# A change to a kernel

A Trainium2 kernel in Tile. Each change is traced through the code before it is run; then its result is given, and at the end why.

## The inputs

From the reference program:

~~~python
D_MODEL = 1024
BATCH = 1
SEQ = 2048
DEPTH = 1
N_MEM = 256
RMS_EPS = 1e-6
RG_HEADS = 8
RG_HEAD_DIM = 64
RG_W = RG_HEADS * RG_HEAD_DIM
CONV_WIDTH = 4
LRU_C = 8.0
DA_HEADS = 4
DA_HEAD_DIM = 64
DA_V_DIM = 2 * DA_HEAD_DIM
DA_W = DA_HEADS * DA_V_DIM
LAYER_INDEX = 1
LAMBDA_INIT = 0.8 - 0.6 * math.exp(-0.3 * (LAYER_INDEX - 1))
Q_BLOCK = 128
XA_HEADS = 4
XA_HEAD_DIM = 128
XA_W = XA_HEADS * XA_HEAD_DIM
D_MIX = RG_W + DA_W + XA_W
IN_SPLITS = [RG_W, RG_W,
             DA_HEADS * 2 * DA_HEAD_DIM, DA_HEADS * 2 * DA_HEAD_DIM,
             DA_W, DA_W,
             XA_W, XA_W]
D_IN = sum(IN_SPLITS)
kernel_name = "hymba_style_rglru_diffattn_memxattn_layer"
_first_inputs = setup_inputs
_narrow_inputs = setup_inputs
~~~

The reference program's inputs, by name, type and shape:

~~~text
x: float32 [1, 2048, 1024]
mem: float32 [1, 256, 1024]
g_pre: float32 [1024]
g_mem: float32 [1024]
w_in: float32 [1024, 4096]
w_mem_kv: float32 [1024, 1024]
conv_w: float32 [4, 512]
conv_b: float32 [512]
w_rg_a: float32 [8, 64, 64]
b_rg_a: float32 [512]
w_rg_x: float32 [8, 64, 64]
b_rg_x: float32 [512]
lru_lambda: float32 [512]
lambda_q1: float32 [64]
lambda_k1: float32 [64]
lambda_q2: float32 [64]
lambda_k2: float32 [64]
g_subln: float32 [128]
w_out: float32 [1536, 1024]
g_post: float32 [1024]
~~~

## The kernel

This version passes the check below.

~~~python
import math
from contextlib import ExitStack
import concourse.bass as bass
import concourse.tile as tile
from concourse import mybir
from concourse._compat import with_exitstack
from concourse.masks import make_identity
F32 = mybir.dt.float32
F32R = mybir.dt.float32r
AF = mybir.ActivationFunctionType
ALU = mybir.AluOpType
AX = mybir.AxisListType
D = 1024
SEQ = 2048
KB = D // 128
CH = 512
NCH = SEQ // CH
NT = SEQ // 128
NMEM = 256
EPS = 1e-6
LAMBDA_INIT = 0.8 - 0.6 * math.exp(-0.3 * 0.0)
XA_SCALE = 128.0 ** -0.5
DA_SCALE = 0.125
NEG = -1e30
PACE = ((3.08, 5.93, 2.17), (2.8, 6.45, 2.2), (2.22, 8.21, 2.08))
S_GAP, SS_WAIT = 1.2, 6.25
XT_GAP, X1W = 1, 3.17
SQ0, SQ1, SQ_GAP = 0.1, 1.12, 1.39
RGW, XAW, XAT = 1.94, 1.77, 6.23
PRIO, PRS, PRX, PRN, PRM, PRR = 1000, 500, 500, 60, 261, -200
N_E = 12
PAIRS = (
    [("qk", h, (8 + h, 12 + h)) for h in (0, 1)]
    + [("v", 0, (16, 17)), ("g", 0, (20, 21))]
    + [("qk", h, (8 + h, 12 + h)) for h in (2, 3)]
    + [("v", 1, (18, 19)), ("g", 1, (22, 23))]
    + [("xa", h, (28 + h, 24 + h)) for h in range(4)]
    + [("rg", b, (b, 4 + b)) for b in range(4)]
)
ORDER_B = (0, 12, 2, 13, 1, 14, 3, 15, 4, 8, 6, 9, 7, 10, 11, 5)
MEM_PAIRS = [(0, 1), (2, 3), (4, 5), (6, 7)]
V_GPRE, V_GMEM, V_CW = 0, 8, 16
V_CB, V_BA, V_BX, V_LRU, V_SUB, V_N = 16, 20, 24, 28, 32, 49
@with_exitstack
def hybrid_layer(
    ctx: ExitStack,
    tc: tile.TileContext,
    x: bass.AP,
    mem: bass.AP,
    w_in: bass.AP,
    w_mem: bass.AP,
    w_out: bass.AP,
    w_rg: bass.AP,
    vecs: bass.AP,
    lams: bass.AP,
    g_post: bass.AP,
    out: bass.AP,
):
    nc = tc.nc
    PS = bass.MemoryType.PSUM
    const = ctx.enter_context(tc.tile_pool(name="const", bufs=1))
    tiny = ctx.enter_context(tc.tile_pool(name="tiny", bufs=3))
    big = ctx.enter_context(tc.tile_pool(name="big", bufs=6))
    pe = ctx.enter_context(tc.tile_pool(name="pe", bufs=N_E))
    pw = ctx.enter_context(tc.tile_pool(name="pw", bufs=6))
    p4 = ctx.enter_context(tc.tile_pool(name="p4", bufs=7))
    praw = ctx.enter_context(tc.tile_pool(name="praw", bufs=3))
    pt_p = ctx.enter_context(tc.tile_pool(name="pt", bufs=2))
    p2 = ctx.enter_context(tc.tile_pool(name="p2", bufs=9))
    psM = ctx.enter_context(tc.tile_pool(name="psM", bufs=2, space=PS))
    psS = ctx.enter_context(tc.tile_pool(name="psS", bufs=3, space=PS))
    psO = ctx.enter_context(tc.tile_pool(name="psO", bufs=1, space=PS))
    psT = ctx.enter_context(tc.tile_pool(name="psT", bufs=2, space=PS))
    dr = ctx.enter_context(tc.tile_pool(name="dr", bufs=1, space=bass.MemoryType.DRAM))
    def f4(name, shape=(128, 1024), dt=F32, pool=p4):
        return pool.tile(list(shape), dt, tag="f4", name=name)
    def f2(name, shape=(128, 516), dt=F32, pool=p2):
        return pool.tile(list(shape), dt, tag="f2", name=name)
    def bigt(name, shape, dt=F32R):
        return big.tile(list(shape), dt, tag="big", name=name)
    def ps_m(name, shape=(128, 512)):
        return psM.tile(list(shape), F32, tag="M", name=name)
    def ps_s(name, shape=(128, 512)):
        return psS.tile(list(shape), F32, tag="S", name=name)
    def ps_o(name, shape=(128, 512)):
        return psO.tile(list(shape), F32, tag="O", name=name)
    def ps_t(name, shape=(128, 512)):
        return psT.tile(list(shape), F32, tag="T", name=name)
    def asf(ap):
        return ap.bitcast(F32)
    QD = [[dr.tile([2, 3, 64, CH], F32, name=f"QD{h}{c}") for c in range(NCH)] for h in range(4)]
    KD = [[dr.tile([2, 2, 64, CH], F32, name=f"KD{h}{c}") for c in range(NCH)] for h in range(4)]
    VD = [[dr.tile([128, 2, 4, 128], F32, name=f"VD{h}{c}") for c in range(NCH)] for h in range(4)]
    GD = [[dr.tile([128, CH], F32, name=f"GD{h}{c}") for c in range(NCH)] for h in range(4)]
    KMD = dr.tile([4, 128, 1024], F32, name="KMD")
    YD = [[dr.tile([4, 128, 4, 128], F32, name=f"YD{g}{c}") for c in range(NCH)] for g in range(3)]
    ident = const.tile([128, 128], F32, name="ident")
    ones_r = const.tile([128, 128], F32R, name="ones_r")
    cmask = const.tile([128, 128], F32, name="cmask")
    vec = const.tile([128, V_CW], F32, name="vec")
    vec2 = const.tile([128, V_N - V_CW], F32, name="vec2")
    lam_in = f2("lam_in", (128, 4, 64))
    lam_s = f2("lam_s", (128, 2, 64))
    sp = const.tile([128, 6, 4], F32, name="sp")
    nlam = const.tile([128, 1], F32, name="nlam")
    epsb = const.tile([128, 1], F32, name="epsb")
    nsp8 = const.tile([128, 4], F32, name="nsp8")
    nsp16 = const.tile([128, 4], F32, name="nsp16")
    gsub = const.tile([128, 1], F32, name="gsub")
    tinyb = const.tile([128, 1], F32, name="tinyb")
    nbias = const.tile([128, 8], F32, name="nbias")
    carry = const.tile([128, 4], F32, name="carry")
    halo = const.tile([128, 4, 3], F32, name="halo")
    def setup():
        nc.scalar.preload_act_table_set("natural_log_exp_and_others")
        nc.scalar.dma_start(vec, vecs[:, 0:V_CW])
        make_identity(nc, ident)
        nc.gpsimd.memset(cmask, 0.0)
        nc.gpsimd.affine_select(
            out=cmask, in_=cmask, pattern=[[-1, 128]], compare_op=ALU.is_ge,
            fill=NEG, base=0, channel_multiplier=1)
        nc.vector.memset(epsb, EPS)
        nc.vector.memset(tinyb, 1e-37)
        nc.vector.tensor_scalar(ones_r, ident, 0.0, 1.0, op0=ALU.mult, op1=ALU.add)
    def setup2():
        nc.sync.dma_start(lam_in, lams.unsqueeze(0).to_broadcast([128, 4, 64]))
        nc.sync.dma_start(vec2, vecs[:, V_CW:V_N])
        s = lam_s
        d = sp[:, 0, 0:2]
        lv = lam_in.rearrange("p (a b) d -> p a b d", b=2)
        nc.vector.tensor_mul(s, lv[:, :, 0, :], lv[:, :, 1, :])
        nc.vector.tensor_reduce(out=d, in_=s, op=ALU.add, axis=AX.X)
        nc.scalar.activation(d, d, AF.Exp)
        nc.vector.tensor_sub(nlam, d[:, 1:2], d[:, 0:1])
        nc.vector.tensor_scalar_add(nlam, nlam, -LAMBDA_INIT)
        L = vec2[:, V_LRU:V_LRU + 4]
        neg, ab, z, s1, s2, acc = (sp[:, i, :] for i in range(6))
        nc.vector.tensor_scalar_mul(neg, L, -1.0)
        nc.vector.tensor_max(ab, L, neg)
        nc.scalar.activation(z, ab, AF.Exp, scale=-1.0)
        nc.vector.tensor_scalar_add(s1, z, 2.0)
        nc.vector.reciprocal(s1, s1)
        nc.vector.tensor_mul(s1, s1, z)
        nc.vector.tensor_mul(s2, s1, s1)
        nc.vector.memset(acc, 2.0 / 15)
        for n in (13, 11, 9, 7, 5, 3, 1):
            nc.vector.tensor_mul(acc, acc, s2)
            nc.vector.tensor_scalar_add(acc, acc, 2.0 / n)
        nc.vector.tensor_mul(acc, acc, s1)
        nc.vector.tensor_scalar_max(neg, neg, 0.0)
        nc.vector.tensor_add(acc, acc, neg)
        nc.vector.tensor_scalar_mul(nsp8, acc, -8.0)
        nc.vector.tensor_scalar_mul(nsp16, acc, -16.0)
        nc.vector.tensor_scalar_mul(nbias, vec2[:, V_BA:V_BA + 8], -1.0)
        nc.vector.tensor_scalar_mul(gsub, vec2[:, V_SUB:V_SUB + 1], 1.0 - LAMBDA_INIT)
    now = [0.0]
    streams = []
    def mm(o, w, xx, start, stop):
        nc.tensor.matmul(o, w, xx, start=start, stop=stop)
        now[0] += max(o.free_size(), 256) / 2400.0
    def transpose(o, i):
        nc.tensor.transpose(o, i, ident)
        now[0] += 0.109
    def spawn(gen, delay=0.0):
        streams.append([now[0] + delay, gen])
    def store(fn, delay):
        def go():
            fn()
            return
            yield
        spawn(go(), delay)
    def pump():
        busy = True
        while busy:
            busy = False
            for st in list(streams):
                if st[0] <= now[0]:
                    d = next(st[1], None)
                    if d is None:
                        streams.remove(st)
                    else:
                        st[0] = now[0] + d
                    busy = True
    def drain(cond=None):
        pump()
        while streams and not (cond is not None and cond()):
            now[0] = max(now[0], min(st[0] for st in streams))
            pump()
    def split_weight(raw, hi, lo, eng=nc.gpsimd):
        nc.scalar.copy(hi, raw)
        eng.tensor_sub(lo, raw, asf(hi))
    def mm3(o, wh, wl, xh, xl, first, last):
        mm(o, wh, xh, first, False)
        mm(o, wl, xh, False, False)
        mm(o, wh, xl, False, last)
    def rsqrt_mean(r, ss, n, eng=nc.gpsimd):
        v = tiny.tile(list(r.shape), F32, tag="rsv", name="rsv")
        t = tiny.tile(list(r.shape), F32, tag="rst", name="rst")
        eng.tensor_scalar(v, ss, 1.0 / n, EPS, op0=ALU.mult, op1=ALU.add)
        nc.scalar.activation(r, v, AF.Ln)
        nc.scalar.activation(r, r, AF.Exp, scale=-0.5)
        eng.tensor_mul(t, r, r)
        eng.tensor_mul(t, t, v)
        eng.tensor_scalar(t, t, -0.5, 1.5, op0=ALU.mult, op1=ALU.add)
        eng.tensor_mul(r, r, t)
    def sigmoid(o, z, nb=0.0):
        nc.scalar.activation(o, z, AF.Exp, scale=-1.0, bias=nb)
        nc.scalar.activation(o, o, AF.Ln, bias=1.0)
        nc.scalar.activation(o, o, AF.Exp, scale=-1.0)
    def norm_rows(tiles, eng=nc.gpsimd):
        for _ in norm_steps(tiles, 0.0, eng):
            pass
    def norm_steps(tiles, gap, eng=nc.gpsimd):
        n = len(tiles)
        ss = tiny.tile([128, n, 2], F32, tag="ss", name="ss")
        for i, row in enumerate(tiles):
            for j, p in enumerate(row):
                junk = f2("junk", (128, 512))
                nc.scalar.activation(junk, p, AF.Square, accum_out=ss[:, i, j:j + 1])
                yield gap
        r = tiny.tile([128, n], F32, tag="rs", name="rs")
        with tc.high_priority(offset=2000):
            eng.tensor_add(r, ss[:, :, 0], ss[:, :, 1])
            rsqrt_mean(r, r, D, eng)
            for i, row in enumerate(tiles):
                for p in row:
                    nc.vector.tensor_scalar_mul(p, p, r[:, i:i + 1])
    def transpose_norm(tiles, dst, gcol):
        n = len(tiles)
        per = 4 // n
        for k0 in range(0, KB, per):
            t = ps_t("xt", (128, per, n, 128))
            for kb in range(k0, k0 + per):
                for i in range(n):
                    transpose(t[:, kb - k0, i, :], tiles[i][kb // 4][:, (kb % 4) * 128:(kb % 4) * 128 + 128])
            with tc.high_priority(offset=2000):
                for kb in range(k0, k0 + per):
                    tf = t[:, kb - k0].rearrange("p a b -> p (a b)")
                    g = vec[:, gcol + kb:gcol + kb + 1]
                    nc.scalar.activation(dst[0][:, kb, :], tf, AF.Copy, scale=g)
                    nc.vector.scalar_tensor_tensor(dst[1][:, kb, :], tf, g, asf(dst[0][:, kb, :]),
                                                   op0=ALU.mult, op1=ALU.subtract)
            yield XT_GAP
    wsrc = [w_mem[i] for i in range(16)] + [w_in[4 * p + i] for p in (*range(16), *ORDER_B) for i in range(4)]
    wraw, wcv = {}, {}
    def w_load(*ids):
        for i in ids:
            if i < len(wsrc):
                wraw[i] = praw.tile([128, 512], F32, tag="raw", name="wraw")
                nc.sync.dma_start(wraw[i], wsrc[i])
    def w_conv(*ids, eng=nc.gpsimd):
        for i in ids:
            if i < len(wsrc):
                w = wcv[i] = f4("wp", (128, 2, 2, 256), F32R, pw)
                split_weight(wraw.pop(i), w[:, 0].rearrange("p a b -> p (a b)"),
                             w[:, 1].rearrange("p a b -> p (a b)"), eng)
                if i >= 16:
                    w_load(i + 3)
                elif i % 2 and i < 9:
                    w_pair(i + 7)
    def w_pair(i):
        t = f4("wraw2", (128, 2, 512))
        nc.sync.dma_start(t, w_mem[i:i + 2].rearrange("i p c -> p i c"))
        wraw[i], wraw[i + 1] = t[:, 0, :], t[:, 1, :]
    def load_rows(src, n, name):
        ts = []
        for i in range(n):
            row = [f2(name, (128, 512), pool=pe) for _ in range(2)]
            for j in range(2):
                nc.sync.dma_start(row[j], src[i * 128:(i + 1) * 128, j * 512:(j + 1) * 512])
            ts.append(row)
        return ts
    def new_hnT(c):
        hnT[c] = [bigt(f"hnT{c}{l}", (128, KB, CH)) for l in range(2)]
    def prep_x(c, rows, wait=6.0):
        if wait:
            yield from norm_steps(rows, SQ1 if c else SQ0)
            yield wait
        new_hnT(c)
        yield from transpose_norm(rows, hnT[c], V_GPRE)
        ready.add(c)
    hnT = {}
    ready = set()
    stored = set()
    setup()
    mrows = load_rows(mem, 2, "memx")
    w_pair(0)
    w_pair(2)
    xr0 = load_rows(x, 4, "xrow")
    w_pair(4)
    w_pair(6)
    xb = bigt("xrows", (128, 4, 2, 512), F32)
    xr1 = [[xb[:, i, j, :] for j in range(2)] for i in range(4)]
    mT = bigt("memT", (128, 2, KB, NMEM))
    memT = [mT[:, 0], mT[:, 1]]
    norm_rows(mrows, nc.vector)
    for _ in transpose_norm(mrows, memT, V_GMEM):
        pass
    w_conv(0, 1, 2, 3)
    kmh = f4("kmh", (128, 4, NMEM), F32R)
    kml = f4("kml", (128, 4, NMEM), F32R)
    spawn(prep_x(0, xr0))
    store(setup2, 90.0)
    def store_km(i, ts):
        for j, t in enumerate(ts):
            nc.sync.dma_start(KMD[i + j], asf(t).rearrange("p a b -> p (a b)"))
    for p in range(4):
        i0 = 4 * p
        if p == 2:
            vmh = f4("vmh", (128, 2, 512), F32R)
            vml = f4("vml", (128, 2, 512), F32R)
            w_load(16, 17, 18)
            for i in range(4):
                nc.sync.dma_start(xb[:, i].rearrange("p a b -> p (a b)"), x[CH + i * 128:CH + (i + 1) * 128, :])
            spawn(prep_x(1, xr1, X1W))
        for half in range(2):
            o = ps_m("kv", (128, 256))
            for kb in range(KB):
                w = wcv[i0 + kb // 2]
                if p < 2:
                    cs = slice(half * 128, half * 128 + 128)
                    mm3(o, w[:, 0, kb % 2, cs], w[:, 1, kb % 2, cs],
                        memT[0][:, kb, :], memT[1][:, kb, :], kb == 0, kb == KB - 1)
                else:
                    tk = slice(half * 128, half * 128 + 128)
                    mm3(o, memT[0][:, kb, tk], memT[1][:, kb, tk], w[:, 0, kb % 2, :], w[:, 1, kb % 2, :],
                        kb == 0, kb == KB - 1)
                if half == 1 and kb in (1, 3):
                    w_conv(i0 + 6 + kb // 2)
                pump()
            if p < 2:
                hi, lo = kmh[:, 2 * p + half, :], kml[:, 2 * p + half, :]
            else:
                cs = slice((p - 2) * 256, (p - 2) * 256 + 256)
                hi, lo = vmh[:, half, cs], vml[:, half, cs]
            nc.scalar.copy(hi, o)
            nc.vector.tensor_sub(lo, o, asf(hi))
            if half == 0:
                w_conv(i0 + 4, i0 + 5)
            elif p % 2:
                store(lambda i=p - 1, ts=(kmh, kml) if p == 1 else (vmh, vml): store_km(i, ts), 4.0)
    state = {}
    def ev_qk(h, c, which, o):
        t = f4("qkhl", (128, 2, CH), F32R)
        if which == 0:
            nc.scalar.activation(t[:, 0], o, AF.Copy, scale=DA_SCALE)
            nc.vector.scalar_tensor_tensor(t[:, 1], o, DA_SCALE, asf(t[:, 0]), op0=ALU.mult, op1=ALU.subtract)
        else:
            nc.scalar.copy(t[:, 0], o)
            nc.vector.tensor_sub(t[:, 1], o, asf(t[:, 0]))
        def st():
            for k in range(2):
                rows = asf(t[k * 64:(k + 1) * 64])
                dst = (QD, KD)[which][h][c][k]
                nc.sync.dma_start(dst[0:2].rearrange("l r t -> r l t"), rows)
                if which == 0:
                    nc.sync.dma_start(dst[2], rows[:, 0, :])
        store(st, 3.0)
    def ev_v(hp, c, half, o):
        t = f4("vhl", (128, 2, 2, 2, 128), F32R)
        ov = o.rearrange("p (t h d) -> p h t d", t=2, h=2)
        for hh in range(2):
            nc.scalar.copy(t[:, 0, hh], ov[:, hh])
            nc.vector.tensor_sub(t[:, 1, hh], ov[:, hh], asf(t[:, 0, hh]))
        def st():
            for hh in range(2):
                nc.sync.dma_start(VD[2 * hp + hh][c][:, :, 2 * half:2 * half + 2, :], asf(t[:, :, hh]))
        store(st, 3.0)
    def ev_g(hp, c, half, o):
        t = f2("gs", (128, CH))
        sigmoid(t, o)
        nc.vector.tensor_mul(t, o, t)
        store(lambda: nc.sync.dma_start(GD[2 * hp + half][c], t), 4.0)
    def store_y(g, k, c, y):
        nc.sync.dma_start(YD[g][c][:, :, k, :].rearrange("t p k -> p t k"),
                          y.rearrange("p (t k) -> p t k", k=128))
    def load_km():
        for i, n in enumerate(("kmh", "kml", "vmh", "vml")):
            t = state[n] = f4(n, (128, 4, 256) if i < 2 else (128, 2, 512), F32R)
            nc.sync.dma_start(asf(t).rearrange("p a b -> p (a b)"), KMD[i])
    def ev_xa(h, c, which, o):
        if which == 0:
            sg = f2("xag", (128, CH))
            sigmoid(sg, o)
            nc.vector.tensor_mul(sg, o, sg)
            state["xag"] = sg
            return
        sg = state.pop("xag")
        q = f4("xaq", (128, 2, CH), F32R)
        nc.scalar.copy(q[:, 0], o)
        nc.vector.tensor_sub(q[:, 1], o, asf(q[:, 0]))
        state["xa_live"] = state.get("xa_live", 0) + 1
        spawn(xa_steps(h, c, q, sg), XAW)
    def xa_steps(h, c, q, sg):
        kmh, kml, vmh, vml = (state[n] for n in ("kmh", "kml", "vmh", "vml"))
        P = f4("xap", (128, 4, 256))
        nm = tiny.tile([128, 4], F32, tag="xam", name="xam")
        l = tiny.tile([128, 4], F32, tag="xal", name="xal")
        for j in range(2):
            s = ps_s("xas", (128, 2, 256))
            for b in range(2):
                i = 2 * j + b
                ts = slice(i * 128, i * 128 + 128)
                mm3(s[:, b, :], q[:, 0, ts], q[:, 1, ts], kmh[:, h, :], kml[:, h, :], True, True)
            js = slice(2 * j, 2 * j + 2)
            with tc.high_priority(offset=PRX):
                nc.vector.tensor_reduce(out=nm[:, js], in_=s, op=ALU.max, axis=AX.X)
                nc.vector.tensor_scalar_mul(nm[:, js], nm[:, js], -XA_SCALE)
                for b in range(2):
                    i = 2 * j + b
                    nc.scalar.activation(P[:, i, :], s[:, b, :], AF.Exp, scale=XA_SCALE,
                                         bias=nm[:, i:i + 1], accum_out=l[:, i:i + 1])
        nc.vector.reciprocal(l, l)
        for i in range(4):
            nc.gpsimd.tensor_scalar(P[:, i, :], P[:, i, :], l[:, i:i + 1], 1.0, op0=ALU.mult, op1=ALU.mult)
        yield XAT
        o = None
        es = slice(h * 128, h * 128 + 128)
        for m in range(2):
            t = ps_t("xat")
            for i in range(4):
                transpose(t[:, i * 128:(i + 1) * 128], P[:, i, m * 128:(m + 1) * 128])
            hl = f4("xapt", (128, 2, CH), F32R)
            hi, lo = hl[:, 0, :], hl[:, 1, :]
            with tc.high_priority(offset=PRX):
                nc.scalar.copy(hi, t)
                nc.vector.tensor_sub(lo, t, asf(hi))
            yield 2.0
            if o is None:
                o = ps_s("xao")
            mm3(o, vmh[:, m, es], vml[:, m, es], hi, lo, m == 0, m == 1)
        nc.vector.tensor_mul(sg, o, sg)
        store(lambda: store_y(2, h, c, sg), 3.0)
        state["xa_live"] -= 1
    def rg_weights():
        raw = f4("rgraw", (128, 1024))
        nc.sync.dma_start(raw, w_rg)
        state["rgh"] = f4("rgh", (128, 4, 2, 128), F32R)
        state["rgl"] = f4("rgl", (128, 4, 2, 128), F32R)
        split_weight(raw, state["rgh"].rearrange("p a b c -> p (a b c)"),
                     state["rgl"].rearrange("p a b c -> p (a b c)"))
    def ev_rg(b, c, which, o):
        if which == 0:
            if c % 2:
                drain(lambda: not state["xa_live"])
            xr = f2("xr")
            if c == 0:
                nc.gpsimd.memset(xr[:, 0:3], 0.0)
            else:
                nc.gpsimd.tensor_copy(xr[:, 0:3], halo[:, b, :])
            nc.scalar.copy(xr[:, 3:515], o)
            if c < NCH - 1:
                nc.gpsimd.tensor_copy(halo[:, b, :], xr[:, 512:515])
            xc = f2("xc")
            cw = 4 * b
            nc.vector.tensor_scalar(xc[:, 0:CH], xr[:, 0:CH], vec2[:, cw:cw + 1], vec2[:, V_CB + b:V_CB + b + 1],
                                    op0=ALU.mult, op1=ALU.add)
            for k in range(1, 4):
                nc.vector.scalar_tensor_tensor(xc[:, 0:CH], xr[:, k:k + CH], vec2[:, cw + k:cw + k + 1],
                                               xc[:, 0:CH], op0=ALU.mult, op1=ALU.add)
            xh = f4("xchl", (128, 2, CH), F32R)
            nc.vector.tensor_copy(xh[:, 0], xc[:, 0:CH])
            nc.gpsimd.tensor_sub(xh[:, 1], xc[:, 0:CH], asf(xh[:, 0]))
            state["xc"] = xc, xh
            return
        xc, xh = state.pop("xc")
        gs = f2("rgg", (128, CH))
        sigmoid(gs, o)
        nc.vector.tensor_mul(gs, o, gs)
        state["rg_live"] = state.get("rg_live", 0) + 1
        spawn(rg_gates(b, c, xc, xh, gs), RGW)
    def rg_gates(b, c, xc, xh, gs):
        while state["xa_live"]:
            yield 0.5
        if "rgh" not in state:
            rg_weights()
            yield 5.0
        ri = f4("ri", (128, 2, CH))
        for g in range(2):
            o = ps_s("rgo")
            mm3(o, state["rgh"][:, b, g, :], state["rgl"][:, b, g, :], xh[:, 0], xh[:, 1], True, True)
            with tc.high_priority(offset=PRX):
                sigmoid(ri[:, g, :], o, nbias[:, 4 * g + b:4 * g + b + 1])
        with tc.high_priority(offset=PRR):
            r, i = ri[:, 0, :], ri[:, 1, :]
            a = f2("rga", (128, CH))
            nc.scalar.activation(a, r, AF.Exp, scale=nsp8[:, b:b + 1])
            nc.scalar.activation(r, r, AF.Exp, scale=nsp16[:, b:b + 1])
            nc.gpsimd.tensor_mul(i, i, xc[:, 0:CH])
            nc.vector.tensor_scalar(r, r, 1.0, 1.0, op0=ALU.min, op1=ALU.subtract)
            nc.scalar.activation(r, r, AF.Ln, scale=-1.0, bias=tinyb)
            nc.scalar.activation(r, r, AF.Exp, scale=0.5)
            nc.gpsimd.tensor_mul(i, i, r)
            nc.vector.tensor_tensor_scan(r, a, i, 0.0 if c == 0 else carry[:, b:b + 1], op0=ALU.mult, op1=ALU.add)
            if c < NCH - 1:
                nc.gpsimd.tensor_copy(carry[:, b:b + 1], r[:, CH - 1:CH])
            nc.vector.tensor_mul(r, r, gs)
        state["rg_live"] -= 1
        store(lambda: store_y(0, b, c, r), 11.0)
    room = {"kv": 2, "e": 0}
    kt, vt, kready = {}, {}, {}
    probs = {}
    done = set()
    normed = set()
    def has(kind, idx, part):
        return (kind, idx, part) in stored
    def keys(h, c, t):
        nc.sync.dma_start(asf(t), KD[h][c].rearrange("c l r t -> (l r) c t"))
    def kv_stream():
        for h in range(4):
            while room["kv"] < 1 or not has("qk", h, 0) or not has("v", h // 2, 0) or (h == 3 and "b" not in state):
                yield 0.5
            room["kv"] -= 1
            t = bigt("kv", (128, 4, 1024))
            kt[h, 0] = [t[:, i, :].rearrange("p (c t) -> p c t", c=2) for i in range(2)]
            vt[h, 0] = [t[:, 2 + i, :].rearrange("p (l t e) -> p l t e", l=2, t=4) for i in range(2)]
            for i in range(2):
                keys(h, i, kt[h, 0][i])
                nc.sync.dma_start(asf(vt[h, 0][i]), VD[h][i])
            kready[h, 0] = now[0] + 7.0
        for h in range(4):
            while not has("qk", h, 1) or not has("v", h // 2, 1):
                yield 0.5
            for what in range(2):
                while room["kv"] < 1:
                    yield 0.5
                room["kv"] -= 1
                t = bigt("kv", (128, 4, 1024))
                if what == 0:
                    kt[h, 1] = [t[:, i, :].rearrange("p (c t) -> p c t", c=2) for i in range(4)]
                    for i in range(4):
                        keys(h, i, kt[h, 1][i])
                    kready[h, 1] = now[0] + 7.0
                else:
                    vt[h, 1] = [t[:, i, :].rearrange("p (l t e) -> p l t e", l=2, t=4) for i in range(4)]
                    for i in range(4):
                        nc.sync.dma_start(asf(vt[h, 1][i]), VD[h][i])
    def load_q2(h, qb):
        t = f2("q2", (128, 2, 2, 128), F32R)
        cs = slice((qb % 4) * 128, (qb % 4) * 128 + 128)
        for ab in range(2):
            nc.sync.dma_start(asf(t[:, ab]), QD[h][qb // 4][:, ab:ab + 2, :, cs].rearrange("c l r t -> (l r) c t"))
        return t
    def pace(i):
        return PACE[0 if "b" not in state else 2 if state["kind"] == "out" else 1][i]
    def s_stream(jobs):
        q2s = {}
        def q2_load(i):
            if i < 2 * len(jobs) and i not in q2s:
                h, pr = jobs[i // 2]
                if has("qk", h, pr // 4):
                    q2s[i] = load_q2(h, 2 * pr + i % 2)
        due = now[0]
        for ij, (h, pr) in enumerate(jobs):
            while 2 * ij not in q2s:
                q2_load(2 * ij)
                yield 0.5
            while kready.get((h, pr // 4), 1e9) > now[0]:
                yield 0.5
            due = max(due, now[0] - 3.0)
            ks = kt[h, pr // 4]
            P = []
            for b in range(2):
                qb = 2 * pr + b
                q2_load(2 * ij + b)
                q2 = q2s.pop(2 * ij + b)
                q2_load(2 * ij + b + 1)
                kend = (qb + 1) * 128
                nk = (kend + 511) // 512
                nm = tiny.tile([128, 2, nk], F32, tag="nm", name="nm")
                l = tiny.tile([128, 2, nk], F32, tag="l", name="l")
                e = {}
                for kc in range(nk):
                    w = min(512, kend - 512 * kc)
                    while room["e"] < 2:
                        yield 0.4
                    room["e"] -= 2
                    for c in range(2):
                        e[kc, c] = f2("e", (128, 512), pool=pe)
                        s = ps_s("s")
                        for ab in range(2):
                            mm(s[:, 0:w], q2[:, ab, c, :], ks[kc][:, c, 0:w], ab == 0, ab == 1)
                        with tc.high_priority(offset=PRS):
                            if kc == nk - 1:
                                nc.vector.tensor_add(s[:, w - 128:w], s[:, w - 128:w], cmask)
                            nc.vector.tensor_reduce(out=nm[:, c, kc:kc + 1], in_=s[:, 0:w], op=ALU.max, axis=AX.X,
                                                    negate=True)
                            nc.scalar.activation(e[kc, c][:, 0:w], s[:, 0:w], AF.Exp, bias=nm[:, c, kc:kc + 1],
                                                 accum_out=l[:, c, kc:kc + 1])
                        due += pace(0)
                        yield max(S_GAP, due - now[0])
                with tc.high_priority(offset=PRN):
                    f = tiny.tile([128, 2, nk], F32, tag="f", name="f")
                    if nk == 1:
                        nc.vector.reciprocal(f, l)
                        nc.vector.tensor_mul(f[:, 1, :], f[:, 1, :], nlam)
                    else:
                        m = tiny.tile([128, 2, 1], F32, tag="m", name="m")
                        r = tiny.tile([128, 2, 1], F32, tag="r", name="r")
                        nc.vector.tensor_reduce(out=m, in_=nm, op=ALU.min, axis=AX.X)
                        nc.vector.tensor_sub(f, m.to_broadcast([128, 2, nk]), nm)
                        nc.scalar.activation(f, f, AF.Exp)
                        nc.vector.tensor_mul(l, l, f)
                        nc.vector.tensor_reduce(out=r, in_=l, op=ALU.add, axis=AX.X)
                        nc.vector.reciprocal(r, r)
                        nc.vector.tensor_mul(r[:, 1, :], r[:, 1, :], nlam)
                        nc.vector.tensor_mul(f, f, r.to_broadcast([128, 2, nk]))
                    for kc in range(nk):
                        w = min(512, kend - 512 * kc)
                        e1, e2 = (e[kc, c][:, 0:w] for c in range(2))
                        nc.gpsimd.tensor_scalar(e2, e2, f[:, 1, kc:kc + 1], 1.0, op0=ALU.mult, op1=ALU.mult)
                        nc.vector.scalar_tensor_tensor(e1, e1, f[:, 0, kc:kc + 1], e2, op0=ALU.mult, op1=ALU.add)
                P.append([e[kc, 0] for kc in range(nk)])
                room["e"] += nk
            probs[h, pr] = now[0] + pace(1), P
            if pr == 7:
                room["kv"] += 1
    def t_stream(jobs):
        for h, pr in jobs:
            while (h, pr) not in probs or probs[h, pr][0] > now[0] or (h, pr // 4) not in vt:
                yield 0.4
            while not has("g", h // 2, pr // 4):
                yield 0.5
            _, P = probs.pop((h, pr))
            vs = vt[h, pr // 4]
            o = ps_o("o", (128, 256))
            prev = None
            def pv(kp, hi, lo):
                for k in range(2):
                    kb = 2 * kp + k
                    last = kb == 2 * pr + 1
                    cs = slice(k * 256, k * 256 + (128 if last else 256))
                    ot = o[:, 128:256] if last else o
                    v = vs[kb // 4]
                    mm3(ot, v[:, 0, kb % 4, :], v[:, 1, kb % 4, :], hi[:, cs], lo[:, cs], kb == 0, last)
            for kp in range(pr + 1):
                t = ps_t("pt")
                hl = pt_p.tile([128, 2, 512], F32R, tag="pt", name="pthl")
                hi, lo = hl[:, 0, :], hl[:, 1, :]
                n = 0
                for k in range(2):
                    kb = 2 * kp + k
                    ks = slice((kb % 4) * 128, (kb % 4) * 128 + 128)
                    for b in range(2):
                        if kb <= 2 * pr + b:
                            transpose(t[:, n:n + 128], P[b][kb // 4][:, ks])
                            n += 128
                with tc.high_priority(offset=PRIO):
                    nc.scalar.copy(hi[:, 0:n], t[:, 0:n])
                    nc.vector.tensor_sub(lo[:, 0:n], t[:, 0:n], asf(hi[:, 0:n]))
                if kp % 2 == 1 or kp == pr:
                    room["e"] += 2
                if prev is not None:
                    pv(*prev)
                prev = kp, hi, lo
                yield pace(2)
            pv(*prev)
            done.add((h, pr))
            if pr in (3, 7):
                room["kv"] += 1
            A = f2("oa", (128, 2, 256))
            gt = f2("gt", (128, 256))
            c, j = divmod(pr, 2)
            nc.sync.dma_start(gt, GD[h][c][:, j * 256:j * 256 + 256])
            nc.scalar.copy(A[:, 0, :], o)
            nc.gpsimd.tensor_mul(A[:, 1, :], A[:, 0, :], A[:, 0, :])
            B = f2("sq", (128, 2, 256), F32R)
            nc.scalar.copy(B[:, 0, :], A[:, 1, :])
            nc.gpsimd.tensor_sub(B[:, 1, :], A[:, 1, :], asf(B[:, 0, :]))
            nc.gpsimd.tensor_mul(A[:, 0, :], A[:, 0, :], gt)
            spawn(subln(h, pr, A, B), SS_WAIT)
            yield 0.5
    def subln(h, pr, A, B):
        c, j = divmod(pr, 2)
        s = ps_t("ss", (128, 256))
        mm(s, ones_r, B[:, 0, :], True, False)
        mm(s, ones_r, B[:, 1, :], False, True)
        r = A[:, 1, :]
        nc.scalar.activation(r, s, AF.Ln, scale=1.0 / 128, bias=epsb)
        nc.scalar.activation(r, r, AF.Exp, scale=-0.5)
        nc.vector.scalar_tensor_tensor(r, A[:, 0, :], gsub, r, op0=ALU.mult, op1=ALU.mult)
        yield 3.0
        nc.sync.dma_start(YD[1][c][2 * j:2 * j + 2, :, h, :].rearrange("t p k -> p t k"),
                          r.rearrange("p (t k) -> p t k", k=128))
        normed.add((h, pr))
    def project(chunks, i0, order, hooks):
        for p, (kind, idx, cols) in enumerate(PAIRS[n] for n in order):
            state["kind"] = kind
            if kind == "xa" and idx == 0:
                drain(lambda: not state.get("rg_live"))
                state.pop("rgh", None)
                load_km()
            ip = i0 + 4 * p
            for u in range(4):
                hooks.get((p, u), lambda: None)()
                c, half = chunks[u // 2], u % 2
                while c not in ready:
                    drain(lambda: c in ready)
                o = ps_m("ip")
                hh, hl = hnT[c]
                steps = []
                for kb in range(KB):
                    w = wcv[ip + kb // 2]
                    if kind == "v":
                        for t in range(2):
                            tk = slice((2 * half + t) * 128, (2 * half + t + 1) * 128)
                            ot = o[:, t * 256:(t + 1) * 256]
                            steps.append((t, kb, ot, hh[:, kb, tk], hl[:, kb, tk], w[:, 0, kb % 2, :],
                                          w[:, 1, kb % 2, :]))
                    else:
                        cs = slice(half * 128, half * 128 + 128)
                        steps.append((0, kb, o, w[:, 0, kb % 2, cs], w[:, 1, kb % 2, cs], hh[:, kb, :], hl[:, kb, :]))
                steps.sort(key=lambda s: s[:2])
                for t, kb, ot, wh, wl, xh, xl in steps:
                    mm3(ot, wh, wl, xh, xl, kb == 0, kb == KB - 1)
                    if u == 3 and kb in (1, 3) and t == (kind == "v"):
                        w_conv(ip + 6 + kb // 2)
                    pump()
                with tc.high_priority(offset=PRM):
                    {"qk": ev_qk, "v": ev_v, "g": ev_g, "xa": ev_xa, "rg": ev_rg}[kind](idx, c, half, o)
                if u < 2:
                    w_conv(ip + 4 + u)
            store(lambda k=(kind, idx, chunks[0] // 2): stored.add(k), 5.0)
    def load_x(c):
        return load_rows(x[c * CH:(c + 1) * CH, :], 4, "xrow")
    jobs = [(h, pr) for h in range(4) for pr in range(4)] + [(h, pr) for h in range(4) for pr in range(4, 8)]
    def start_attention():
        room["e"] = N_E
        spawn(kv_stream())
        spawn(s_stream(jobs))
        spawn(t_stream(jobs))
    xn = {}
    def next_x():
        drain(lambda: all(job in done for job in jobs[:12]))
        room["e"] -= 8
        room["kv"] -= 2
        xn[2] = load_x(2)
        xb = bigt("xrows", (128, 4, 2, 512), F32)
        xn[3] = [[xb[:, i, j, :] for j in range(2)] for i in range(4)]
        for i in range(4):
            t0 = 3 * CH + i * 128
            nc.sync.dma_start(xb[:, i].rearrange("p a b -> p (a b)"), x[t0:t0 + 128, :])
        for c in (2, 3):
            spawn(norm_steps(xn[c], SQ_GAP), 6.0 if c == 2 else 20.0)
    def prep_next(c):
        yield from prep_x(c, xn.pop(c), False)
        if c == 2:
            room["e"] += 8
        else:
            room["kv"] += 1
    def start_b():
        state["b"] = True
        room["kv"] += 1
        spawn(prep_next(3))
    project((0, 1), 16, range(16), {
        (2, 0): start_attention,
        (13, 0): next_x,
        (15, 2): lambda: spawn(prep_next(2)),
    })
    wout, grans = {}, {}
    def y_granule(tt, grp):
        g = f4("yg", (128, 2, 4, 128), F32R)
        raw = praw.tile([128, 512], F32, tag="raw", name="yraw")
        nc.sync.dma_start(raw, YD[grp][tt // 4][tt % 4])
        split_weight(raw, g[:, 0].rearrange("p a b -> p (a b)"), g[:, 1].rearrange("p a b -> p (a b)"))
        return g
    def load_wout(grp):
        if grp == 1:
            t = [[f4("wo", (128, D), F32R, pw if kb < 3 else p4) for kb in range(4)] for _ in range(2)]
        else:
            bt = [bigt("wout", (128, 4, D)) for _ in range(2)]
            t = [[b[:, kb, :] for kb in range(4)] for b in bt]
        for kb in range(4):
            raw = f4("woraw")
            nc.sync.dma_start(raw, w_out[4 * grp + kb])
            for j in range(2):
                cs = slice(j * 512, (j + 1) * 512)
                split_weight(raw[:, cs], t[0][kb][:, cs], t[1][kb][:, cs], nc.vector if j else nc.gpsimd)
        wout[grp] = t
    def last_pair():
        grans[0, 0] = y_granule(0, 0)
        load_wout(0)
    project((2, 3), 80, ORDER_B, {(0, 0): start_b, (15, 2): last_pair})
    def y_ready(tt, grp):
        return grp != 1 or all((h, tt // 2) in normed for h in range(4))
    state["kind"] = "out"
    grans[0, 2] = y_granule(0, 2)
    load_wout(2)
    if y_ready(0, 1):
        grans[0, 1] = y_granule(0, 1)
    load_wout(1)
    gp = [f2("gp", (128, 512)) for _ in range(2)]
    for j in range(2):
        nc.sync.dma_start(gp[j], g_post[j * 512:(j + 1) * 512].unsqueeze(0).to_broadcast([128, 512]))
    GRP = (0, 2, 1)
    def get_y(tt, grp):
        if (tt, grp) not in grans:
            drain(lambda: y_ready(tt, grp))
            grans[tt, grp] = y_granule(tt, grp)
        return grans[tt, grp]
    for tt in range(NT):
        res = f4("res")
        ss = tiny.tile([128, 2], F32, tag="oss", name="oss")
        os = [None, None]
        order = [(half, grp) for half in range(2) for grp in GRP] if tt else \
                [(half, grp) for grp in GRP for half in range(2)]
        for half, grp in order:
            cs = slice(half * 512, half * 512 + 512)
            g, wt = get_y(tt, grp), wout[grp]
            if os[half] is None:
                os[half] = ps_m("po")
            o = os[half]
            for kb in range(4):
                mm3(o, g[:, 0, kb, :], g[:, 1, kb, :], wt[0][kb][:, cs], wt[1][kb][:, cs],
                    grp == GRP[0] and kb == 0, grp == GRP[2] and kb == 3)
                pump()
            if half == 1:
                del grans[tt, grp]
                if tt + 1 < NT and y_ready(tt + 1, grp):
                    grans[tt + 1, grp] = y_granule(tt + 1, grp)
            if grp == GRP[2]:
                junk = f2("junk", (128, 512))
                nc.scalar.activation(junk, o, AF.Square, accum_out=ss[:, half:half + 1])
                nc.vector.tensor_mul(res[:, cs], o, gp[half])
        r = tiny.tile([128, 1], F32, tag="r3", name="r3")
        xt = f4("xres")
        nc.sync.dma_start(xt, x[tt * 128:(tt + 1) * 128, :])
        nc.vector.tensor_add(ss[:, 0:1], ss[:, 0:1], ss[:, 1:2])
        rsqrt_mean(r, ss[:, 0:1], D, nc.vector)
        for j in range(2):
            cs = slice(j * 512, (j + 1) * 512)
            nc.vector.scalar_tensor_tensor(res[:, cs], res[:, cs], r, xt[:, cs], op0=ALU.mult, op1=ALU.add)
            if tt == NT - 1:
                nc.sync.dma_start(out[tt * 128:(tt + 1) * 128, cs], res[:, cs])
        if tt < NT - 1:
            nc.sync.dma_start(out[tt * 128:(tt + 1) * 128, :], res)
def kernel(**inputs):
    import numpy as _np
    import concourse.bacc as _bacc
    import concourse.tile as _tile
    from concourse import mybir as _mybir
    from concourse.bass_utils import run_bass_kernel_spmd as _run
    a = {k: _np.asarray(v) for k, v in inputs.items()}
    def pieces(w, pairs):
        w = w.reshape(4, 2, 128, -1, 128)
        return _np.stack([
            w[:, :, :, list(p), :].transpose(0, 2, 1, 3, 4).reshape(4, 128, 512) for p in pairs
        ]).reshape(-1, 128, 512)
    def cols(v, n):
        return v.reshape(n, 128).T
    w_rg = _np.zeros((128, 4, 2, 128), _np.float32)
    for g, w in enumerate((a["w_rg_a"], a["w_rg_x"])):
        for b in range(4):
            for hh in range(2):
                s = slice(64 * hh, 64 * hh + 64)
                w_rg[s, b, g, s] = w[2 * b + hh]
    vecs = _np.concatenate([
        cols(a["g_pre"], 8), cols(a["g_mem"], 8),
        a["conv_w"].reshape(4, 4, 128).transpose(2, 1, 0).reshape(128, 16),
        cols(a["conv_b"], 4), cols(a["b_rg_a"], 4), cols(a["b_rg_x"], 4),
        cols(a["lru_lambda"], 4), cols(a["g_subln"], 1)], axis=1)
    lams = _np.stack([a["lambda_q1"], a["lambda_k1"], a["lambda_q2"], a["lambda_k2"]])
    feeds = [
        ("x", a["x"].reshape(SEQ, D)),
        ("mem", a["mem"].reshape(NMEM, D)),
        ("w_in", pieces(a["w_in"], [p[2] for p in PAIRS])),
        ("w_mem", pieces(a["w_mem_kv"], MEM_PAIRS)),
        ("w_out", a["w_out"].reshape(12, 128, D)),
        ("w_rg", w_rg.reshape(128, 1024)),
        ("vecs", vecs),
        ("lams", lams),
        ("g_post", a["g_post"]),
    ]
    nc = _bacc.Bacc("TRN2", target_bir_lowering=False, num_devices=1)
    arrays, args = {}, []
    for name, v in feeds:
        v = _np.ascontiguousarray(v)
        arrays[f"in_{name}_dram"] = v
        args.append(nc.dram_tensor(f"in_{name}_dram", v.shape, _mybir.dt.from_np(v.dtype),
                                   kind="ExternalInput").ap())
    args.append(nc.dram_tensor("out_0_dram", (SEQ, D), _mybir.dt.from_np(_np.dtype("float32")),
                               kind="ExternalOutput").ap())
    with _tile.TileContext(nc) as tc:
        with tc.manual_schedule(engines={mybir.EngineType.PE}):
            hybrid_layer(tc, *args)
    r = _run(nc, [arrays], core_ids=[0])
    return r.results[0]["out_0_dram"].reshape(1, SEQ, D)
~~~

## The check

Each version is built for the chip and then run in the instruction-level simulator with its race detector on. The run must end, and the outputs must be finite and agree with the reference within bounds. A version can fail by a data race, a semaphore race, a deadlock, NaN or inf, wrong values, a read of memory that it has not written, or a refusal by the build. The simulator fills memory that was never written with NaN and refuses most reads of bytes that still belong to an earlier tile. Tile gives a tile its slot at its first write; tiles of one tag take their slots in the order in which the code first writes them, while other ready work may be reordered; a deadlock over slots is found when the kernel is built. The race detector takes semaphore waits and drains, with what follows from them, as order. Queue order serves between TensorE's matmuls and transposes, except in the row-tile case below; on another engine it does not order a compute instruction's write after an earlier compute instruction's read, whatever the distance. It also counts as data races, when nothing orders them, two engines on one PSUM bank and 32-partition quadrant, reads included; two matmuls from different row tiles of one tiling mode into one bank and quadrant; and two Pool instructions in which different Q7 cores both read or both write the same 16 partitions, the cores being counted from each operand's start partition. A wait on an engine's compute instruction covers its earlier compute instructions. Most reads of SBUF or PSUM bytes last written under another tensor's name are refused, padding included.

## Change 1, to the kernel above

~~~diff
--- before.py
+++ after.py
@@ -26,7 +26,7 @@
 S_GAP, SS_WAIT = 1.2, 6.25
 XT_GAP, X1W = 1, 3.17
 SQ0, SQ1, SQ_GAP = 0.1, 1.12, 1.39
-RGW, XAW, XAT = 1.94, 1.77, 6.23
+RGW, XAW, XAT = 5.0, 1.77, 6.23
 PRIO, PRS, PRX, PRN, PRM, PRR = 1000, 500, 500, 60, 261, -200
 N_E = 12
 PAIRS = (
@@ -37,7 +37,8 @@
     + [("xa", h, (28 + h, 24 + h)) for h in range(4)]
     + [("rg", b, (b, 4 + b)) for b in range(4)]
 )
-ORDER_B = (0, 12, 2, 13, 1, 14, 3, 15, 4, 8, 6, 9, 7, 10, 11, 5)
+ORDER_A = (0, 2, 3, 12, 1, 8, 4, 6, 13, 7, 9, 14, 10, 15, 11, 5)
+ORDER_B = (0, 2, 12, 3, 8, 1, 13, 9, 4, 6, 14, 7, 10, 15, 11, 5)
 MEM_PAIRS = [(0, 1), (2, 3), (4, 5), (6, 7)]
 V_GPRE, V_GMEM, V_CW = 0, 8, 16
 V_CB, V_BA, V_BX, V_LRU, V_SUB, V_N = 16, 20, 24, 28, 32, 49
@@ -92,7 +93,8 @@
     KD = [[dr.tile([2, 2, 64, CH], F32, name=f"KD{h}{c}") for c in range(NCH)] for h in range(4)]
     VD = [[dr.tile([128, 2, 4, 128], F32, name=f"VD{h}{c}") for c in range(NCH)] for h in range(4)]
     GD = [[dr.tile([128, CH], F32, name=f"GD{h}{c}") for c in range(NCH)] for h in range(4)]
-    KMD = dr.tile([4, 128, 1024], F32, name="KMD")
+    KMD = dr.tile([4, 128, 4, 256], F32, name="KMD")
+    RGD = dr.tile([4, 128, 2, 256], F32, name="RGD")
     YD = [[dr.tile([4, 128, 4, 128], F32, name=f"YD{g}{c}") for c in range(NCH)] for g in range(3)]
     ident = const.tile([128, 128], F32, name="ident")
     ones_r = const.tile([128, 128], F32R, name="ones_r")
@@ -241,7 +243,7 @@
                     nc.vector.scalar_tensor_tensor(dst[1][:, kb, :], tf, g, asf(dst[0][:, kb, :]),
                                                    op0=ALU.mult, op1=ALU.subtract)
             yield XT_GAP
-    wsrc = [w_mem[i] for i in range(16)] + [w_in[4 * p + i] for p in (*range(16), *ORDER_B) for i in range(4)]
+    wsrc = [w_mem[i] for i in range(16)] + [w_in[4 * p + i] for p in (*ORDER_A, *ORDER_B) for i in range(4)]
     wraw, wcv = {}, {}
     def w_load(*ids):
         for i in ids:
@@ -300,10 +302,15 @@
     kmh = f4("kmh", (128, 4, NMEM), F32R)
     kml = f4("kml", (128, 4, NMEM), F32R)
     spawn(prep_x(0, xr0))
-    store(setup2, 90.0)
+    store(setup2, 45.0)
     def store_km(i, ts):
         for j, t in enumerate(ts):
-            nc.sync.dma_start(KMD[i + j], asf(t).rearrange("p a b -> p (a b)"))
+            if i == 0:
+                nc.sync.dma_start(KMD[:, :, j, :].rearrange("h p m -> p h m"), asf(t))
+            else:
+                for m in range(2):
+                    nc.sync.dma_start(KMD[:, :, 2 + j, m * 128:m * 128 + 128].rearrange("h p e -> p h e"),
+                                      asf(t)[:, m, :].rearrange("p (h e) -> p h e", e=128))
     for p in range(4):
         i0 = 4 * p
         if p == 2:
@@ -374,12 +381,14 @@
     def store_y(g, k, c, y):
         nc.sync.dma_start(YD[g][c][:, :, k, :].rearrange("t p k -> p t k"),
                           y.rearrange("p (t k) -> p t k", k=128))
-    def load_km():
-        for i, n in enumerate(("kmh", "kml", "vmh", "vml")):
-            t = state[n] = f4(n, (128, 4, 256) if i < 2 else (128, 2, 512), F32R)
-            nc.sync.dma_start(asf(t).rearrange("p a b -> p (a b)"), KMD[i])
+    def load_km(h):
+        t = f4("km", (128, 4, 256), F32R)
+        nc.sync.dma_start(asf(t), KMD[h])
+        return t
     def ev_xa(h, c, which, o):
         if which == 0:
+            if c % 2 == 0:
+                state["km"] = load_km(h)
             sg = f2("xag", (128, CH))
             sigmoid(sg, o)
             nc.vector.tensor_mul(sg, o, sg)
@@ -389,10 +398,9 @@
         q = f4("xaq", (128, 2, CH), F32R)
         nc.scalar.copy(q[:, 0], o)
         nc.vector.tensor_sub(q[:, 1], o, asf(q[:, 0]))
-        state["xa_live"] = state.get("xa_live", 0) + 1
-        spawn(xa_steps(h, c, q, sg), XAW)
-    def xa_steps(h, c, q, sg):
-        kmh, kml, vmh, vml = (state[n] for n in ("kmh", "kml", "vmh", "vml"))
+        spawn(xa_steps(h, c, q, sg, state["km"]), XAW)
+    def xa_steps(h, c, q, sg, km):
+        kmh, kml, vmh, vml = (km[:, i, :] for i in range(4))
         P = f4("xap", (128, 4, 256))
         nm = tiny.tile([128, 4], F32, tag="xam", name="xam")
         l = tiny.tile([128, 4], F32, tag="xal", name="xal")
@@ -401,7 +409,7 @@
             for b in range(2):
                 i = 2 * j + b
                 ts = slice(i * 128, i * 128 + 128)
-                mm3(s[:, b, :], q[:, 0, ts], q[:, 1, ts], kmh[:, h, :], kml[:, h, :], True, True)
+                mm3(s[:, b, :], q[:, 0, ts], q[:, 1, ts], kmh, kml, True, True)
             js = slice(2 * j, 2 * j + 2)
             with tc.high_priority(offset=PRX):
                 nc.vector.tensor_reduce(out=nm[:, js], in_=s, op=ALU.max, axis=AX.X)
@@ -415,8 +423,8 @@
             nc.gpsimd.tensor_scalar(P[:, i, :], P[:, i, :], l[:, i:i + 1], 1.0, op0=ALU.mult, op1=ALU.mult)
         yield XAT
         o = None
-        es = slice(h * 128, h * 128 + 128)
         for m in range(2):
+            es = slice(m * 128, m * 128 + 128)
             t = ps_t("xat")
             for i in range(4):
                 transpose(t[:, i * 128:(i + 1) * 128], P[:, i, m * 128:(m + 1) * 128])
@@ -428,21 +436,23 @@
             yield 2.0
             if o is None:
                 o = ps_s("xao")
-            mm3(o, vmh[:, m, es], vml[:, m, es], hi, lo, m == 0, m == 1)
+            mm3(o, vmh[:, es], vml[:, es], hi, lo, m == 0, m == 1)
         nc.vector.tensor_mul(sg, o, sg)
         store(lambda: store_y(2, h, c, sg), 3.0)
-        state["xa_live"] -= 1
     def rg_weights():
         raw = f4("rgraw", (128, 1024))
         nc.sync.dma_start(raw, w_rg)
-        state["rgh"] = f4("rgh", (128, 4, 2, 128), F32R)
-        state["rgl"] = f4("rgl", (128, 4, 2, 128), F32R)
-        split_weight(raw, state["rgh"].rearrange("p a b c -> p (a b c)"),
-                     state["rgl"].rearrange("p a b c -> p (a b c)"))
+        hl = [f4(n, (128, 4, 256), F32R) for n in ("rgh", "rgl")]
+        split_weight(raw, *(t.rearrange("p a b -> p (a b)") for t in hl))
+        def st():
+            for j, t in enumerate(hl):
+                nc.sync.dma_start(RGD[:, :, j, :].rearrange("b p m -> p b m"), asf(t))
+        store(st, 9.0)
     def ev_rg(b, c, which, o):
         if which == 0:
-            if c % 2:
-                drain(lambda: not state["xa_live"])
+            if c % 2 == 0:
+                state["rgw"] = f2("rgw", (128, 2, 2, 128), F32R)
+                nc.sync.dma_start(asf(state["rgw"]).rearrange("p a b c -> p a (b c)"), RGD[b])
             xr = f2("xr")
             if c == 0:
                 nc.gpsimd.memset(xr[:, 0:3], 0.0)
@@ -467,20 +477,15 @@
         gs = f2("rgg", (128, CH))
         sigmoid(gs, o)
         nc.vector.tensor_mul(gs, o, gs)
-        state["rg_live"] = state.get("rg_live", 0) + 1
-        spawn(rg_gates(b, c, xc, xh, gs), RGW)
-    def rg_gates(b, c, xc, xh, gs):
-        while state["xa_live"]:
-            yield 0.5
-        if "rgh" not in state:
-            rg_weights()
-            yield 5.0
+        spawn(rg_gates(b, c, xc, xh, gs, state["rgw"]), RGW)
+    def rg_gates(b, c, xc, xh, gs, w):
         ri = f4("ri", (128, 2, CH))
         for g in range(2):
             o = ps_s("rgo")
-            mm3(o, state["rgh"][:, b, g, :], state["rgl"][:, b, g, :], xh[:, 0], xh[:, 1], True, True)
+            mm3(o, w[:, 0, g, :], w[:, 1, g, :], xh[:, 0], xh[:, 1], True, True)
             with tc.high_priority(offset=PRX):
                 sigmoid(ri[:, g, :], o, nbias[:, 4 * g + b:4 * g + b + 1])
+            yield 0.6
         with tc.high_priority(offset=PRR):
             r, i = ri[:, 0, :], ri[:, 1, :]
             a = f2("rga", (128, CH))
@@ -495,7 +500,6 @@
             if c < NCH - 1:
                 nc.gpsimd.tensor_copy(carry[:, b:b + 1], r[:, CH - 1:CH])
             nc.vector.tensor_mul(r, r, gs)
-        state["rg_live"] -= 1
         store(lambda: store_y(0, b, c, r), 11.0)
     room = {"kv": 2, "e": 0}
     kt, vt, kready = {}, {}, {}
@@ -686,10 +690,6 @@
     def project(chunks, i0, order, hooks):
         for p, (kind, idx, cols) in enumerate(PAIRS[n] for n in order):
             state["kind"] = kind
-            if kind == "xa" and idx == 0:
-                drain(lambda: not state.get("rg_live"))
-                state.pop("rgh", None)
-                load_km()
             ip = i0 + 4 * p
             for u in range(4):
                 hooks.get((p, u), lambda: None)()
@@ -752,7 +752,8 @@
         state["b"] = True
         room["kv"] += 1
         spawn(prep_next(3))
-    project((0, 1), 16, range(16), {
+    project((0, 1), 16, ORDER_A, {
+        (1, 0): rg_weights,
         (2, 0): start_attention,
         (13, 0): next_x,
         (15, 2): lambda: spawn(prep_next(2)),
~~~

### Trace

1. The hunks in order:
- `RGW` goes from 1.94 to 5.0, the delay before `rg_gates`.
- `ORDER_A` is new and `ORDER_B` is permuted; they drive `wsrc` and both `project` calls.
- `KMD` becomes [4,128,4,256], and `RGD` [4,128,2,256] is a new DRAM tile.
- `setup2` moves from 90 to 45.
- `store_km` writes per-head slices.
- `load_km(h)` loads one `f4` tile, carried in `state["km"]`; `xa_steps` takes `km`, and `es` follows `m`.
- `rg_weights` splits once and stores to `RGD`. `rgw` is an `f2` tile of 2048 bytes per partition.
- `xa_live`, `rg_live`, their drains and the block in `project` go. `yield 0.6` appears in the gate loop.
- Hook `(1, 0): rg_weights` is added.

2. Do the orders cover every pair, with weights matching columns? `ORDER_A` = 0,2,3,12,1,8,4,6,13,7,9,14,10,15,11,5 holds each of 0..15 once. `ORDER_B` = 0,2,12,3,8,1,13,9,4,6,14,7,10,15,11,5 does too. `wsrc` has 16 + 64 + 64 entries, so pass A starts at 16 and pass B at 80, as the calls say. `project` takes `PAIRS[n] for n in order` from the same tuples, so weights and evacuations agree.

3. Does `KMD` hold what `xa_steps` expects? With i = 0, `KMD[:, :, j, :]` viewed as p h m is [128,4,256], matching `kmh`/`kml` as (head, memory token). With p = 3 the lambda passes i = 2; for m = 0 and 1, columns m*128.. of slot 2+j receive `asf(t)[:, m, :]` as p h e, [128,4,128]. All four slots of all heads are written. `load_km(h)` reads [128,4,256]. `km[:, 2, m*128:m*128+128]` is then block m, head h, equal to the former `vmh[:, m, es]`. The stores are traced within 4 µs of the memory phase's pairs, long before position 5, the first `xa`.

4. Does `RGD` hold the gate weights before they are read? The raw row is (b, g, 128), so `hl` as (4,256) keeps b outer. The store writes RGD[b,p,j,:] for j = 0 and 1. The load into `p a (b c)` gives w[:,0,g,:] high and w[:,1,g,:] low. The hook runs at position 1 and its store 9 µs later. One pair alone advances `now` by 4*24*0.2133 = 20.5, so the store is traced in position 1, and the first `RGD[b]` read is at position 3. The write precedes the read in the trace, and the DRAM tile's dependency is tracked. The DMA page of the Trainium skill says a DMA reading another's output needs its completion semaphore; Tile emits that wait.

5. Can `setup2` come too late for `vec2`, `nlam` or `nsp8`? Memory transposes give 1.7, so it is due near 46.7. The memory phase ends near 1.7 + 20.5 + 7 = 29.2, and position 0 ends near 49.7. So it is traced in position 0. Attention starts at position 2 and rg at position 3, both later.

6. Can state be mixed between chunks? Units run c0 half 0, c0 half 1, c1 half 0, c1 half 1. `state["km"]` and `state["rgw"]` are set at the first unit and handed by value to both spawns; `xc` and `xag` are popped before the next set. Gates of c0 start 5 µs after unit 1 and end near 6.2; those of c1 start after unit 3. `carry[:, b]` is thus written by c0 before c1 scans it. No reference to the removed counters remains in `ev_rg`, `rg_gates` or `project`.

7. Now xa and rg overlap. Do the S banks deadlock? `psS` has 3. `rgo` is read by `sigmoid` before `yield 0.6`, `xas` before `XAT`, and s tiles before their yield. Only `xao` lives across a yield, for 2 µs, with the next chunk's xao about 10 µs later. At least one slot always turns over.

8. Do the 7 `f4` slots suffice? For rg then xa at bare pace, with T = 0 at the rg start: xchl 5.1–15.8 and 15.4–26.1, ri 15.2–27.5 and 25.5–37.7, km from 25.6, xaq from 30.7, xap from 32.5. Near 26 the live ones are xchl, ri, ri, km: 4. In the tail of an xa pair under rg they are km, xap, xapt, xchl: 4. The hook adds raw, rgh, rgl beside one or two qkhl/vhl: 5. In pass B both orders end with pair 5, so the last `qkhl`, three `yg`, two `wo` and `woraw` still total 7, with xa3 and rg3 already finished.

9. Do the 9 `f2` slots suffice? This is tighter, since a q2 without a slot would stop the ordered TensorE stream. Long-lived tiles are rgw, xc, rgg, xag, two q2, `oa`, `sq`. At the second rg unit pair, rgw, xc0, rgg0, xc1 could meet q2, q2, oa, sq: 8. A lingering xag makes 9. Its delays come to about 15 µs past its pair, while unit 2 ends at 15.4 without attention matmuls and later with them, so it has usually gone. The transients xr, gt, rga and junk free without any later TensorE work. A `t_stream` catch-up could hold two oa/sq pairs; that it comes mainly at position 2, where no xa or rg is live, is only a guess. No cycle is shown, though the margin is slim.

10. Do the attention gates still open? `next_x` at position 13 waits for heads 0 to 2, which need qk2 (6), v1 (7) and g1 (9), all stored. Head 3 waits for `"b"` and qk3, stored after pass A. In pass B, qk0, v0 and g0 sit at 0, 1 and 3, before their jobs. The `room["kv"]` count is 2-3+3-2 = 0, then +1 at `start_b`: unchanged. `last_pair` at (15,2) still finds chunk 2's hnT tiles finished.

11. Are the new operands legal? F32R tiles filled through `asf` by sync DMA without cast feed only matmuls, in SBUF. Pool ops start at partition 0 and touch no PSUM. DRAM tiles add no SBUF.

12. The riskiest new access is the `rgw` load from `RGD` in an `f2` slot; the hook at (1, 0) with its 9 µs store closes the data side. What remains is slot pressure in `p2`, possible but not found to close a cycle. The forecast is a pass.

Verdict before the run: it passes the check (chance of passing: 80 in 100).

### Result

The version passed the check. It also gave the right result on a Trainium2 chip.

## Why change 1 passed

A near version deadlocked:

~~~text
DeadlockException: Deadlock detected!
Tile kv_12401 (needed by I-12402, InstDMACopy from kernel.py::512) is waiting for a slot of tag 'big' of pool 'big' (bufs=6); all of that tag's slots are held by kv_10469, kv_10899, wout_11586, wout_11587, wout_11832, wout_11833.
Tile xapt_12026 (needed by I-12027, InstTensorCopy from kernel.py::434) is waiting for a slot of tag 'f4' of pool 'p4' (bufs=7); all of that tag's slots are held by km_11484, wo_11866, wo_11870, xap_11918, yg_11827, yg_11858, yg_12001.
[cut]
~~~

From that version to this one:

~~~diff
--- before.py
+++ after.py
@@ -39,5 +39,5 @@
 )
 ORDER_A = (0, 2, 3, 12, 1, 8, 4, 6, 13, 7, 9, 14, 10, 15, 11, 5)
-ORDER_B = (0, 2, 12, 3, 8, 1, 13, 9, 4, 6, 14, 7, 10, 5, 15, 11)
+ORDER_B = (0, 2, 12, 3, 8, 1, 13, 9, 4, 6, 14, 7, 10, 15, 11, 5)
 MEM_PAIRS = [(0, 1), (2, 3), (4, 5), (6, 7)]
 V_GPRE, V_GMEM, V_CW = 0, 8, 16
@@ -303,5 +303,5 @@
     kml = f4("kml", (128, 4, NMEM), F32R)
     spawn(prep_x(0, xr0))
-    store(setup2, 90.0)
+    store(setup2, 45.0)
     def store_km(i, ts):
         for j, t in enumerate(ts):
~~~

The tightest place is the `f4` pool of 7 slots where pass B turns into the output projection. `ORDER_B` keeps it right by ending `10, 15, 11, 5`: the last `xa` pair sits at position 14, with one plain `qk` pair behind it. Its `xa_steps` need 1.77 + 6.23 + 2.0 + 2.0 = 12 µs of delays after they are spawned, plus about 3.4 of their own TensorE time, and the last pair gives about 20.5. Both `xapt` tiles are therefore written, and `km` has its last read, before `load_wout(2)`, `load_wout(1)` and the later `y_granule` calls ask for slots.

The near version ended `10, 5, 15, 11`, so the `xa` pair of head 3 came last. Its message shows `xapt_12026` waiting while `f4` is held by one `km`, one `xap`, three `yg` and two `wo`: seven. The `yg` and `wo` tiles are freed by output matmuls. `xap` and `km` need the transposes and matmuls that follow a written `xapt`. PE is under `manual_schedule`, so those output matmuls stand later in its order. The wait on `kv_12401` in `big` is likely a consequence, since the held `kv` tiles are also freed by TensorE work.

The deciding rule comes from the message and the slot rule of the check: tiles of one tag take slots in the order of first write. The other difference, 90.0 to 45.0 for `setup2`, was not run alone.

The trace in hindsight. Step 8 decided it: it counted the last `qkhl`, three `yg`, two `wo` and `woraw` as 7, with head 3's `xa` already finished because pair 5 is last. Step 12 named the `rgw` load and `p2` as the riskiest place instead of this one.

Step 5 is false in "memory phase ends near 1.7 + 20.5 + 7 = 29.2". Only chunk 0's 32 transposes (3.5) fall in it; chunk 1's start after it, so it ends near 25.7. Its "position 0 ends near 49.7" is false too: unit 2 drains until chunk 1 is ready, at about 41.8, and units 2 and 3 add 10.2, so position 0 ends near 52. Position 0 still contains 46.7.

Step 8 is false in "xchl 5.1–15.8": the second gate reads `xh` after `yield 0.6`, so it lasts to about 17.1. Step 6's "end near 6.2" and step 8's ends for the second `xchl` and for both `ri` leave out the same gate matmuls and are each about 1.3 or more too early. The order in step 6 and the counts of 4 stand.

Step 9 rested on guesses, "usually gone" and "mainly at position 2"; the pass settles that doubt for the build.

To carry over. When a change reorders work or lets load tiles live per pair, count the pool's slots at the end of the last pass, where the next phase's long-lived tiles are written, and check that every delayed step with a tile still to write is traced before them in the fixed TensorE order, or gets a slot that no later work in that order has to free.
